# A change to a kernel

A Trainium2 kernel in Tile. Each change is traced through the code before it is run; then its result is given, and at the end why.

## The inputs

From the reference program:

~~~python
D_MODEL = 1024
BATCH = 1
SEQ = 512
DEPTH = 2
N_MEM = 256
D_FF = 2816
D_CONV = D_MODEL // 2
CONV_WIDTH = 31
D_SGU = D_MODEL - D_CONV
SGU_HEADS = 4
SGU_HEAD_DIM = D_SGU // SGU_HEADS
CHUNK = 128
POOL_WINDOWS = (2, 4, 8, 16)
POOL_GROUPS = len(POOL_WINDOWS)
POOL_GROUP_DIM = D_MODEL // POOL_GROUPS
XA_HEADS = 4
XA_HEAD_DIM = D_MODEL // XA_HEADS
N_EVEN = (DEPTH + 1) // 2
N_ODD = DEPTH // 2
EPS = 1e-6
kernel_name = "hybrid_conv_sgu_pool_macaron_xattn"
~~~

The reference program's inputs, by name, type and shape:

~~~text
x: float32 [1, 512, 1024]
mem: float32 [1, 256, 1024]
ffn1_pre_g: float32 [2, 1024]
ffn1_w_gu: float32 [2, 1024, 5632]
ffn1_w_down: float32 [2, 2816, 1024]
ffn1_post_g: float32 [2, 1024]
mix_pre_g: float32 [2, 1024]
mix_post_g: float32 [2, 1024]
ev_w_in: float32 [1, 1024, 2048]
ev_conv_w: float32 [1, 31, 512]
ev_conv_b: float32 [1, 512]
ev_conv_ln_g: float32 [1, 512]
ev_conv_ln_b: float32 [1, 512]
ev_sgu_ln_g: float32 [1, 512]
ev_sgu_ln_b: float32 [1, 512]
ev_sgu_w: float32 [1, 4, 128, 128]
ev_sgu_b: float32 [1, 4, 128]
ev_w_out: float32 [1, 1024, 1024]
od_w_in: float32 [1, 1024, 1024]
od_w_group: float32 [1, 4, 256, 256]
od_scale: float32 [1, 1024]
od_w_out: float32 [1, 1024, 1024]
xa_pre_g: float32 [2, 1024]
xa_mem_g: float32 [2, 1024]
xa_w_q: float32 [2, 1024, 1024]
xa_w_kv: float32 [2, 1024, 2048]
xa_w_o: float32 [2, 1024, 1024]
xa_post_g: float32 [2, 1024]
ffn2_pre_g: float32 [2, 1024]
ffn2_w_gu: float32 [2, 1024, 5632]
ffn2_w_down: float32 [2, 2816, 1024]
ffn2_post_g: float32 [2, 1024]
~~~

## The kernel

This version passes the check below.

~~~python
import concourse.bass as bass
from concourse import mybir
from concourse.masks import make_identity
F32 = mybir.dt.float32
F32R = mybir.dt.float32r
BF16 = mybir.dt.bfloat16
AF = mybir.ActivationFunctionType
ALU = mybir.AluOpType
P = 128
D = 1024
KD = D // P
SEQ = 512
NT = SEQ // P
DEPTH = 2
NMEM = 256
FF = 2816
NFF = FF // P
CONV = 31
DC = 512
HEADS = 4
WINDOWS = (2, 4, 8, 16)
EPS = 1e-6
N_S = 13
N_Q = 3
N_W = 5
TAIL = 8
WARM = 3
CUT = 4
def trunk_kernel(tc, x, mem, ffn1_pre_g, ffn1_w_gu, ffn1_w_down, ffn1_post_g,
                 mix_pre_g, mix_post_g,
                 ev_w_in, ev_conv_w, ev_conv_b, ev_conv_ln_g, ev_conv_ln_b,
                 ev_sgu_ln_g, ev_sgu_ln_b, ev_sgu_w, ev_sgu_b, ev_w_out,
                 od_w_in, od_w_group, od_scale, od_w_out,
                 xa_pre_g, xa_mem_g, xa_w_q, xa_w_kv, xa_w_o, xa_post_g,
                 ffn2_pre_g, ffn2_w_gu, ffn2_w_down, ffn2_post_g, out):
    from contextlib import ExitStack
    nc = tc.nc
    with ExitStack() as es:
        cst = es.enter_context(tc.tile_pool(name="cst", bufs=1))
        wp = es.enter_context(tc.tile_pool(name="wp", bufs=N_W))
        sp = es.enter_context(tc.tile_pool(name="sp", bufs=N_S))
        qp = es.enter_context(tc.tile_pool(name="qp", bufs=N_Q))
        gp = es.enter_context(tc.tile_pool(name="gp", bufs=1))
        tp = es.enter_context(tc.tile_pool(name="tp", bufs=2))
        sm = es.enter_context(tc.tile_pool(name="sm", bufs=32))
        pa = es.enter_context(tc.tile_pool(name="pa", bufs=4, space=bass.MemoryType.PSUM))
        pb = es.enter_context(tc.tile_pool(name="pb", bufs=2, space=bass.MemoryType.PSUM))
        dr = es.enter_context(tc.tile_pool(name="dr", bufs=1, space=bass.MemoryType.DRAM))
        pt = es.enter_context(tc.tile_pool(name="pt", bufs=2, space=bass.MemoryType.PSUM))
        h = cst.tile([P, NT, D], F32, name="h")
        ident = cst.tile([P, P], F32, name="ident")
        make_identity(nc, ident)
        nhalf = cst.tile([P, 1], F32, name="nhalf")
        nc.vector.memset(nhalf, -0.5)
        def big(dt=F32R, shape=(P, 4, SEQ)):
            return sp.tile(list(shape), dt, name="big", tag="big")
        def qt(shape, dt=F32):
            return qp.tile(list(shape), dt, name="q4", tag="q4")
        def small(n=1, tag=None):
            return sm.tile([P, n], F32, name=tag or "small", tag="small")
        def split(hi, lo, src):
            nc.scalar.copy(out=hi, in_=src)
            nc.vector.tensor_tensor(out=lo, in0=src, in1=hi.bitcast(F32), op=ALU.subtract)
        def mm3(ps, lhs, rhs, start, stop):
            nc.tensor.matmul(out=ps, lhsT=lhs[0], rhs=rhs[0], start=start, stop=False)
            nc.tensor.matmul(out=ps, lhsT=lhs[0], rhs=rhs[1], start=False, stop=False)
            nc.tensor.matmul(out=ps, lhsT=lhs[1], rhs=rhs[0], start=False, stop=stop)
        class Act:
            def __init__(self):
                self.tiles = {}
            def at(self, i):
                if i not in self.tiles:
                    self.tiles[i] = (big(), big())
                return self.tiles[i]
            def __call__(self, k, c0=0, c1=SEQ):
                hi, lo = self.at(k // 4)
                return hi[:, k % 4, c0:c1], lo[:, k % 4, c0:c1]
            def block(self, i, c0, c1):
                hi, lo = self.at(i)
                return hi[:, :, c0:c1], lo[:, :, c0:c1]
        def gain(g, tag):
            gb = gp.tile([P, D], F32, name=tag, tag=tag)
            nc.sync.dma_start(out=gb, in_=g.partition_broadcast(P))
            return gb
        def rsqrt(m, n=1):
            r = small(n, f"r{n}")
            nc.gpsimd.tensor_tensor(out=r, in0=m, in1=nhalf.broadcast_to([P, n]), op=ALU.pow)
            return r
        def rms_transpose(src, gb, dsts):
            xn = qt([P, D])
            ss = small(1, "ss")
            nc.scalar.activation(out=xn, in_=src, func=AF.Square, accum_out=ss)
            m = small(1, "m")
            nc.vector.tensor_scalar(out=m, in0=ss, scalar1=1.0 / D, scalar2=EPS,
                                    op0=ALU.mult, op1=ALU.add)
            r = rsqrt(m)
            nc.vector.scalar_tensor_tensor(out=xn, in0=src, scalar=r, in1=gb,
                                           op0=ALU.mult, op1=ALU.mult)
            def turn():
                for i in range(2):
                    tps = pt.tile([P, 4, P], F32, name="tps", tag="t")
                    for k in range(4):
                        nc.tensor.transpose(tps[:, k, :], xn[:, (4 * i + k) * P:(4 * i + k + 1) * P], ident)
                    split(dsts[i][0], dsts[i][1], tps)
            return turn
        class Prenorm:
            def __init__(self, g, w, c0s):
                self.gb = gain(g, "pre")
                self.x = Act()
                self.turns = []
                self.first = (w, c0s)
                self.ws = None
            def warm(self, raws=(None, None)):
                w, c0s = self.first
                self.ws = sum((w_fm(w, c0, raw) for c0, raw in zip(c0s, raws)), [])
            def tile(self, t):
                self.turns.append(rms_transpose(h[:, t, :], self.gb,
                                                [self.x.block(i, t * P, (t + 1) * P) for i in range(2)]))
            def turn(self):
                self.turns.pop(0)()
        class Finish:
            def __init__(self, l):
                self.l = l
            def tile(self, t):
                for c in (0, 512):
                    nc.sync.dma_start(out=out[0, t * P:(t + 1) * P, c:c + 512], in_=h[:, t, c:c + 512])
            def turn(self):
                pass
            def warm(self):
                pass
        def w_fm_load(w, c0, parts=1):
            raw = wp.tile([P, KD, 256], F32, name="raw", tag="raw", bufs=2)
            n = 256 // parts
            return raw, [lambda i=i: nc.sync.dma_start(
                out=raw[:, :, i * n:(i + 1) * n],
                in_=w[:, c0 + i * n:c0 + (i + 1) * n].rearrange("(k p) n -> p k n", p=P)) for i in range(parts)]
        def w_fm(w, c0, raw=None):
            if raw is None:
                raw, loads = w_fm_load(w, c0)
                loads[0]()
            us = []
            for u in range(2):
                hi = wp.tile([P, KD, P], F32R, name="whi", tag="whi")
                lo = wp.tile([P, KD, P], F32R, name="wlo", tag="wlo")
                split(hi, lo, raw[:, :, u * P:(u + 1) * P])
                us.append(lambda k, hi=hi, lo=lo: (hi[:, k, :], lo[:, k, :]))
            return us
        def w_tm(w, k0, nk, c0):
            raw = wp.tile([P, 4, 512], F32, name="raw", tag="raw", bufs=2)
            nc.sync.dma_start(out=raw[:, :nk, :],
                              in_=w[k0 * P:(k0 + nk) * P, c0:c0 + 512].rearrange("(k p) n -> p k n", p=P))
            us = []
            for u in range(0, nk, 2):
                hi = wp.tile([P, 2, 512], F32R, name="whi", tag="whi")
                lo = wp.tile([P, 2, 512], F32R, name="wlo", tag="wlo")
                split(hi, lo, raw[:, u:u + 2, :])
                us += [(hi[:, i, :], lo[:, i, :]) for i in range(2)]
            return us
        def fm_mm(ps, w, a, nk, c0=0, c1=SEQ):
            for k in range(nk):
                mm3(ps[:, c0:c1], w(k), a(k, c0, c1), k == 0, k == nk - 1)
        def psa():
            return pa.tile([P, 512], F32, name="psa", tag="a")
        def psb():
            return pb.tile([P, 512], F32, name="psb", tag="b")
        def fm_quad(ws, pre, first):
            a = pre.x
            ps = [psb(), psb(), psa(), psa()]
            if first:
                for c0 in (0, 256):
                    for i, (w, p_) in enumerate(zip(ws, ps)):
                        fm_mm(p_, w, a, KD, c0, c0 + 256)
                        if c0 == 0 and i in (0, 2):
                            pre.turn()
            else:
                for w, p_ in zip(ws, ps):
                    fm_mm(p_, w, a, KD)
            return ps
        def tm_part(accs, a, w, ks, c, first, last, ts=range(NT)):
            for k in ks:
                for t in ts:
                    mm3(accs[t], a(k, t * P, (t + 1) * P), w[k], k == first, k == last)
        def tm_out(a, w, k_order, post_g, nxt, macaron=False, part=None, k_base=0):
            gb = gain(post_g, "post")
            f = part
            last = isinstance(nxt, Finish)
            if f is None:
                fg = big(F32)
            scale = (4.0 if macaron else 1.0)
            ms = [None] * NT
            n = len(k_order)
            groups = [k_order[i:i + 4] for i in range(0, n, 4)]
            for c in range(2):
                accs = [psa() for _ in range(NT)]
                wk = {}
                tail = []
                for g in groups:
                    for k, u in zip(sorted(g), w_tm(w, k_base + min(g), len(g), c * 512)):
                        wk[k] = u
                    for k in g:
                        if c == 1 and k_order.index(k) >= n - TAIL:
                            tail.append(k)
                        else:
                            tm_part(accs, a, wk, [k], c, k_order[0], k_order[-1])
                for t in range(NT):
                    if tail:
                        cut = CUT if t == 3 else len(tail)
                        tm_part(accs, a, wk, tail[:cut], c, k_order[0], k_order[-1], [t])
                        if t >= 2:
                            nxt.turn()
                        tm_part(accs, a, wk, tail[cut:], c, k_order[0], k_order[-1], [t])
                        if t == WARM:
                            nxt.warm()
                    cs = slice(c * 512, (c + 1) * 512)
                    ss = small(1, "pss")
                    sq = tp.tile([P, 512], BF16, name="sq", tag="sq", bufs=1)
                    if f is not None:
                        dst = f[t // 2][:, t % 2, cs]
                        nc.vector.tensor_tensor(out=dst, in0=accs[t], in1=dst, op=ALU.add)
                        nc.scalar.activation(out=sq, in_=dst, func=AF.Square, accum_out=ss)
                        nc.vector.tensor_tensor(out=dst, in0=dst, in1=gb[:, cs], op=ALU.mult)
                    else:
                        dst = fg[:, t, :] if c == 0 else tp.tile([P, 512], F32, name="tmp", tag="tmp")
                        nc.scalar.activation(out=sq, in_=accs[t], func=AF.Square, accum_out=ss)
                        nc.vector.tensor_tensor(out=dst, in0=accs[t], in1=gb[:, cs], op=ALU.mult)
                    if c == 0:
                        m0 = small(1, "m0")
                        nc.vector.tensor_scalar(out=m0, in0=ss, scalar1=scale / D, scalar2=scale * EPS,
                                                op0=ALU.mult, op1=ALU.add)
                        ms[t] = m0
                        continue
                    m = small(1, "m")
                    nc.vector.scalar_tensor_tensor(out=m, in0=ss, scalar=scale / D, in1=ms[t],
                                                   op0=ALU.mult, op1=ALU.add)
                    r = rsqrt(m)
                    if f is not None and not last:
                        nc.vector.scalar_tensor_tensor(out=h[:, t, :], in0=f[t // 2][:, t % 2, :], scalar=r,
                                                       in1=h[:, t, :], op0=ALU.mult, op1=ALU.add)
                    else:
                        half0 = fg[:, t, :] if f is None else f[t // 2][:, t % 2, 0:512]
                        for src, s_ in ((half0, slice(0, 512)), (dst, slice(512, 1024))):
                            nc.vector.scalar_tensor_tensor(out=h[:, t, s_], in0=src, scalar=r,
                                                           in1=h[:, t, s_], op0=ALU.mult, op1=ALU.add)
                    nxt.tile(t)
        def ffn(pre, w_gu, w_down, post_g, nxt):
            f = None
            for j0, j1 in ((0, 12), (12, NFF)):
                if j0 and not memory:
                    memory.extend(mem_norm())
                hid = Act()
                for j in range(j0, j1, 2):
                    ws = pre.ws if j == 0 else w_fm(w_gu, j * P) + w_fm(w_gu, FF + j * P)
                    ps = fm_quad([ws[0], ws[2], ws[1], ws[3]], pre, j == 0)
                    for i in range(2):
                        s_ = tp.tile([P, 512], F32, name="tmp", tag="tmp")
                        nc.scalar.activation(out=s_, in_=ps[2 * i], func=AF.Silu)
                        nc.vector.tensor_tensor(out=s_, in0=ps[2 * i + 1], in1=s_, op=ALU.mult)
                        hi, lo = hid(j - j0 + i)
                        split(hi, lo, s_)
                if j0 == 0:
                    f = [big(F32, (P, 2, D)) for _ in range(2)]
                    for c in range(2):
                        accs = [psa() for _ in range(NT)]
                        for k0 in range(0, j1, 4):
                            wk = dict(zip(range(k0, k0 + 4), w_tm(w_down, k0, 4, c * 512)))
                            tm_part(accs, hid, wk, range(k0, k0 + 4), c, 0, j1 - 1)
                        for t in range(NT):
                            nc.scalar.copy(out=f[t // 2][:, t % 2, c * 512:(c + 1) * 512], in_=accs[t])
                else:
                    nx = nxt()
                    tm_out(hid, w_down, list(range(j1 - j0)), post_g, nx, macaron=True, part=f, k_base=j0)
            return nx
        spilled = {}
        memory = []
        def columns(rows, n):
            ps = pt.tile([P, 4, P], F32, name="tps", tag="t")
            nc.tensor.transpose(ps[:, 0, :n], rows[:n, :], ident[:n, :n])
            return ps[:, 0, :n]
        def mem_norm():
            rows = qt([P, P])
            for l in range(DEPTH):
                nc.sync.dma_start(out=rows[l * KD:(l + 1) * KD, :],
                                  in_=xa_mem_g[l].rearrange("(k p) -> k p", p=P))
            mg = cst.tile([P, DEPTH * KD], F32, name="mg")
            nc.vector.tensor_copy(mg, columns(rows, DEPTH * KD))
            mt = big(F32, (P, KD, NMEM))
            for t in range(2):
                xn = qt([P, D])
                mm = qt([P, D])
                nc.sync.dma_start(out=mm, in_=mem[0, t * P:(t + 1) * P, :])
                ss = small(1, "ss")
                nc.scalar.activation(out=xn, in_=mm, func=AF.Square, accum_out=ss)
                m = small(1, "m")
                nc.vector.tensor_scalar(out=m, in0=ss, scalar1=1.0 / D, scalar2=EPS,
                                        op0=ALU.mult, op1=ALU.add)
                r = rsqrt(m)
                nc.scalar.activation(out=xn, in_=mm, func=AF.Copy, scale=r)
                for i in range(2):
                    tps = pt.tile([P, 4, P], F32, name="tps", tag="t")
                    for k in range(4):
                        nc.tensor.transpose(tps[:, k, :], xn[:, (4 * i + k) * P:(4 * i + k + 1) * P], ident)
                    nc.scalar.copy(out=mt[:, 4 * i:4 * i + 4, t * P:(t + 1) * P], in_=tps)
            return mt, mg
        def mem_gain(l):
            mt, mg = memory
            hi = big(F32R, (P, KD, NMEM))
            lo = big(F32R, (P, KD, NMEM))
            for k in range(KD):
                g = mg[:, l * KD + k:l * KD + k + 1]
                nc.scalar.activation(out=hi[:, k, :], in_=mt[:, k, :], func=AF.Copy, scale=g)
                nc.vector.scalar_tensor_tensor(out=lo[:, k, :], in0=mt[:, k, :], scalar=g,
                                               in1=hi[:, k, :].bitcast(F32), op0=ALU.mult, op1=ALU.subtract)
            return hi, lo
        def kv_k(l, mx):
            kh = big(F32R, (P, KD, NMEM))
            kl = big(F32R, (P, KD, NMEM))
            for j in range(0, KD, 2):
                ws = w_fm(xa_w_kv[l], j * P)
                ps = psb().rearrange("p (a b) -> p a b", a=2)
                for i in range(2):
                    for k in range(KD):
                        mm3(ps[:, i, :], ws[i](k), (mx[0][:, k, :], mx[1][:, k, :]), k == 0, k == KD - 1)
                split(kh[:, j:j + 2, :], kl[:, j:j + 2, :], ps)
            return kh, kl
        def kv_v(l, mx):
            vh = big(F32R, (P, 2, D))
            vl = big(F32R, (P, 2, D))
            for c in range(2):
                ps = [psb(), psb()]
                for k0 in (0, 4):
                    us = w_tm(xa_w_kv[l], k0, 4, D + c * 512)
                    for i, u in enumerate(us):
                        k = k0 + i
                        for t in range(2):
                            cs = slice(t * P, (t + 1) * P)
                            mm3(ps[t], (mx[0][:, k, cs], mx[1][:, k, cs]), u, k == 0, k == KD - 1)
                for t in range(2):
                    split(vh[:, t, c * 512:(c + 1) * 512], vl[:, t, c * 512:(c + 1) * 512], ps[t])
            return vh, vl
        def kv_put(l, i, tiles):
            for j, t_ in enumerate(tiles):
                d_ = dr.tile([P, 2048], F32R, name=f"kv{l}_{i + j}")
                nc.gpsimd.dma_start(out=d_, in_=t_.rearrange("p a b -> p (a b)"))
                spilled[l, i + j] = d_
        def kv_get(l):
            got = []
            for i in range(4):
                t_ = big(F32R, (P, KD, NMEM) if i < 2 else (P, 2, D))
                nc.gpsimd.dma_start(out=t_.rearrange("p a b -> p (a b)"), in_=spilled[l, i])
                got.append(t_)
            return tuple(got)
        def layer_stats(src):
            st = small(6, "st")
            nc.vector.bn_stats(out=st, in_=src)
            mv = small(2, "mv")
            nc.vector.bn_aggr(out=mv, in_=st)
            m = small(1, "m")
            nc.vector.tensor_scalar(out=m, in0=mv[:, 1:2], scalar1=EPS, scalar2=None, op0=ALU.add)
            return mv[:, 0:1], rsqrt(m)
        def standardise(dst, src):
            mu, r = layer_stats(src)
            nb = small(1, "nb")
            nc.vector.tensor_scalar(out=nb, in0=mu, scalar1=r, scalar2=-1.0, op0=ALU.mult, op1=ALU.mult)
            nc.scalar.activation(out=dst, in_=src, func=AF.Identity, scale=r, bias=nb)
        def even(pre, l, e, post_g, nxt):
            a = pre.x
            rows = qt([P, DC])
            nc.sync.dma_start(out=rows[0:CONV, :], in_=ev_conv_w[e])
            nc.sync.dma_start(out=rows[CONV:CONV + 1, :], in_=ev_conv_b[e:e + 1, :])
            nc.sync.dma_start(out=rows[CONV + 1:CONV + 2, :], in_=ev_conv_ln_g[e:e + 1, :])
            nc.sync.dma_start(out=rows[CONV + 2:CONV + 3, :], in_=ev_conv_ln_b[e:e + 1, :])
            wsp = qt([P, 4, P])
            nc.sync.dma_start(out=wsp, in_=ev_sgu_w[e].rearrange("h t s -> t h s"))
            nc.gpsimd.affine_select(out=wsp, in_=wsp, pattern=[[0, 4], [-1, P]], compare_op=ALU.is_ge,
                                    fill=0.0, base=0, channel_multiplier=1)
            bsb = cst.tile([P, 4, P], F32, name="bsb")
            nc.sync.dma_start(out=bsb.rearrange("p h t -> p (h t)"),
                              in_=ev_sgu_b[e].rearrange("h t -> (h t)").partition_broadcast(P))
            NR = CONV + 3
            par = cst.tile([P, 4, NR], F32, name="par")
            wst = cst.tile([P, 4, P], F32, name="wst")
            def turn_params():
                pps = pt.tile([P, 4, P], F32, name="tps", tag="t")
                for c in range(4):
                    nc.tensor.transpose(pps[:, c, :NR], rows[:NR, c * P:(c + 1) * P], ident[:NR, :NR])
                nc.vector.tensor_copy(par, pps[:, :, :NR])
                wps = pt.tile([P, 4, P], F32, name="tps", tag="t")
                for hd in range(4):
                    nc.tensor.transpose(wps[:, hd, :], wsp[:, hd, :], ident)
                nc.vector.tensor_copy(wst, wps)
            w_in = ev_w_in[e]
            z = big(F32)
            acc = big(F32)
            def taps(c0):
                for s_ in range(1, CONV):
                    for c in (c0, c0 + 1):
                        nc.vector.scalar_tensor_tensor(
                            out=acc[:, c, s_:], in0=z[:, c, :SEQ - s_],
                            scalar=par[:, c, CONV - 1 - s_:CONV - s_], in1=acc[:, c, s_:],
                            op0=ALU.mult, op1=ALU.add)
            for c in (0, 2):
                ws = w_fm(w_in, c * P) + w_fm(w_in, DC + c * P) if c else pre.ws
                ps = fm_quad([ws[0], ws[2], ws[1], ws[3]], pre, c == 0)
                if c == 0:
                    turn_params()
                for i in range(2):
                    nc.scalar.activation(out=z[:, c + i, :], in_=ps[2 * i + 1], func=AF.Sigmoid)
                    zc = z[:, c + i, :]
                    nc.vector.tensor_tensor(out=zc, in0=ps[2 * i], in1=zc, op=ALU.mult)
                    nc.scalar.activation(out=acc[:, c + i, :], in_=zc, func=AF.Identity,
                                         scale=par[:, c + i, CONV - 1:CONV],
                                         bias=par[:, c + i, CONV:CONV + 1])
            v = big(F32)
            lgb = qt([P, 2, DC])
            nc.sync.dma_start(out=lgb[:, 0, :], in_=ev_sgu_ln_g[e].partition_broadcast(P))
            nc.sync.dma_start(out=lgb[:, 1, :], in_=ev_sgu_ln_b[e].partition_broadcast(P))
            accs = [psa() for _ in range(NT)]
            for k0 in (0, 4):
                wk = dict(zip(range(k0, k0 + 4), w_tm(w_in, k0, 4, 3 * DC)))
                tm_part(accs, a, wk, range(k0, k0 + 4), 0, 0, KD - 1)
            for t in range(NT):
                nc.scalar.activation(out=v[:, t, :], in_=accs[t], func=AF.Gelu)
            for t in range(NT):
                standardise(v[:, t, :], v[:, t, :])
                nc.gpsimd.tensor_tensor(out=v[:, t, :], in0=v[:, t, :], in1=lgb[:, 0, :], op=ALU.mult)
                nc.gpsimd.tensor_tensor(out=v[:, t, :], in0=v[:, t, :], in1=lgb[:, 1, :], op=ALU.add)
            u = big(F32)
            for c in (0, 2):
                wu = w_fm(w_in, 2 * DC + c * P)
                for i in range(2):
                    ps = psb()
                    fm_mm(ps, wu[i], a, KD)
                    nc.scalar.activation(out=u[:, c + i, :], in_=ps, func=AF.Gelu)
            y = Act()
            mx = mem_gain(l)
            kv = kv_k(l, mx)
            for hd in range(4):
                ps = psb()
                for t in range(NT):
                    nc.tensor.matmul(out=ps[:, t * P:(t + 1) * P], lhsT=v[:, t, hd * P:(hd + 1) * P],
                                     rhs=wst[:, hd, :], start=True, stop=True)
                m_ = tp.tile([P, 512], F32, name="tmp", tag="tmp")
                nc.vector.tensor_tensor(out=m_.rearrange("p (n t) -> p n t", n=4),
                                        in0=ps.rearrange("p (n t) -> p n t", n=4),
                                        in1=bsb[:, hd:hd + 1, :].broadcast_to([P, 4, P]), op=ALU.add)
                nc.gpsimd.tensor_tensor(out=m_, in0=m_, in1=u[:, hd, :], op=ALU.mult)
                hi, lo = y(4 + hd)
                split(hi, lo, m_)
            kv += kv_v(l, mx)
            for l1 in range(l + 1, DEPTH):
                mx = mem_gain(l1)
                kv_put(l1, 0, kv_k(l1, mx))
                kv_put(l1, 2, kv_v(l1, mx))
            for c in (0, 2):
                taps(c)
            for t in range(NT):
                cps = pt.tile([P, 4, P], F32, name="tps", tag="t")
                for c in range(4):
                    nc.tensor.transpose(cps[:, c, :], acc[:, c, t * P:(t + 1) * P], ident)
                cf = cps.rearrange("p c n -> p (c n)")
                zn = tp.tile([P, 512], F32, name="tmp", tag="tmp")
                standardise(zn, cf)
                cps = pt.tile([P, 4, P], F32, name="tps", tag="t")
                for c in range(4):
                    nc.tensor.transpose(cps[:, c, :], zn[:, c * P:(c + 1) * P], ident)
                for c in range(4):
                    nc.scalar.activation(out=z[:, c, t * P:(t + 1) * P], in_=cps[:, c, :], func=AF.Silu,
                                         scale=par[:, c, CONV + 1:CONV + 2], bias=par[:, c, CONV + 2:CONV + 3])
                zt = z[:, :, t * P:(t + 1) * P]
                hi, lo = y.block(0, t * P, (t + 1) * P)
                split(hi, lo, zt)
            nx = nxt()
            tm_out(y, ev_w_out[e], [4, 5, 6, 7, 0, 1, 2, 3], post_g, nx)
            return nx, kv
        def odd(pre, l, o, post_g, nxt):
            a = pre.x
            rec = cst.tile([P, 16], F32, name="rec")
            for i in range(15):
                nc.vector.memset(rec[:, i:i + 1], 1.0 / (i + 1))
            rows = qt([P, P])
            nc.sync.dma_start(out=rows[0:KD, :], in_=od_scale[o].rearrange("(k p) -> k p", p=P))
            scl = cst.tile([P, KD], F32, name="scl")
            nc.vector.tensor_copy(scl, columns(rows, KD))
            y = Act()
            ds = {}
            def pool(g):
                w = WINDOWS[g]
                pp = big(F32)
                p_ = pp[:, 0:2, :]
                for i in range(2):
                    nc.scalar.copy(out=pp[:, i, :], in_=pss[g][i])
                cur, other = p_, [pp[:, 2:4, :], qt([P, 2, SEQ])]
                st = 1
                n = 0
                while st < w:
                    dst = other[n % 2]
                    nc.vector.tensor_copy(dst[:, :, :st], cur[:, :, :st])
                    nc.vector.tensor_tensor(out=dst[:, :, st:], in0=cur[:, :, st:], in1=cur[:, :, :SEQ - st],
                                            op=ALU.add)
                    cur = dst
                    st *= 2
                    n += 1
                nc.vector.tensor_tensor(out=cur[:, :, :w - 1], in0=cur[:, :, :w - 1],
                                        in1=rec[:, None, :w - 1].broadcast_to([P, 2, w - 1]), op=ALU.mult)
                nc.vector.tensor_tensor(out=cur[:, :, :w - 1], in0=cur[:, :, :w - 1],
                                        in1=p_[:, :, :w - 1], op=ALU.subtract)
                nc.vector.scalar_tensor_tensor(out=cur[:, :, w - 1:], in0=cur[:, :, w - 1:], scalar=1.0 / w,
                                               in1=p_[:, :, w - 1:], op0=ALU.mult, op1=ALU.subtract)
                d = big()
                split(d[:, 0:2, :], d[:, 2:4, :], cur)
                ds[g] = d
            q_ = fm_quad(pre.ws, pre, True)
            pss = {3: q_[:2], 2: q_[2:], 1: [psa(), psa()]}
            for g in (1, 0):
                ws = w_fm(od_w_in[o], g * 256)
                if g == 0:
                    pss[0] = [psb(), psb()]
                for i in range(2):
                    fm_mm(pss[g][i], ws[i], a, KD)
                pool(g + 2)
            pool(1)
            pool(0)
            graw = wp.tile([P, 4, 2, 256], F32, name="raw", tag="raw", bufs=2)
            nc.sync.dma_start(out=graw, in_=od_w_group[o].rearrange("g (k p) n -> p g k n", p=P))
            for half in (1, 0):
                ghi = wp.tile([P, 2, 2, 256], F32R, name="whi", tag="whi")
                glo = wp.tile([P, 2, 2, 256], F32R, name="wlo", tag="wlo")
                split(ghi, glo, graw[:, 2 * half:2 * half + 2])
                for g in (2 * half + 1, 2 * half):
                    gi = g % 2
                    for j in range(2):
                        ps = psb()
                        for k in range(2):
                            cs = slice(j * P, (j + 1) * P)
                            mm3(ps, (ghi[:, gi, k, cs], glo[:, gi, k, cs]),
                                (ds[g][:, k, :], ds[g][:, 2 + k, :]), k == 0, k == 1)
                        hi, lo = y(2 * g + j)
                        sc = scl[:, 2 * g + j:2 * g + j + 1]
                        nc.scalar.activation(out=hi, in_=ps, func=AF.Copy, scale=sc)
                        nc.vector.scalar_tensor_tensor(out=lo, in0=ps, scalar=sc, in1=hi.bitcast(F32),
                                                       op0=ALU.mult, op1=ALU.subtract)
            nx = nxt()
            tm_out(y, od_w_out[o], [6, 7, 4, 5, 2, 3, 0, 1], post_g, nx)
            kv = kv_get(l)
            return nx, kv
        def xattn(pre, w_q, kv, w_o, post_g, nxt):
            a = pre.x
            q = Act()
            kk, vv = kv[:2], kv[2:]
            probs = {}
            def scores(hd):
                pr = probs[hd] = qt([P, NT, NMEM])
                for t0 in (0, 2):
                    ps = psb().rearrange("p (a b) -> p a b", a=2)
                    for i in range(2):
                        t = t0 + i
                        for k in range(2):
                            kt = 2 * hd + k
                            mm3(ps[:, i, :], q(kt, t * P, (t + 1) * P),
                                (kk[0][:, kt, :], kk[1][:, kt, :]), k == 0, k == 1)
                    mx = small(2, "mx")
                    nc.vector.tensor_reduce(out=mx, in_=ps, axis=mybir.AxisListType.X, op=ALU.max)
                    nc.vector.tensor_scalar(out=mx, in0=mx, scalar1=-1.0 / 16, scalar2=None, op0=ALU.mult)
                    sums = small(2, "sums")
                    for i in range(2):
                        nc.scalar.activation(out=pr[:, t0 + i, :], in_=ps[:, i, :], func=AF.Exp,
                                             scale=1.0 / 16, bias=mx[:, i:i + 1], accum_out=sums[:, i:i + 1])
                    nc.vector.reciprocal(out=sums, in_=sums)
                    for i in range(2):
                        nc.vector.tensor_scalar(out=pr[:, t0 + i, :], in0=pr[:, t0 + i, :],
                                                scalar1=sums[:, i:i + 1], scalar2=None, op0=ALU.mult)
            for hd in (0, 2):
                ws = w_fm(w_q, hd * 256) + w_fm(w_q, (hd + 1) * 256) if hd else pre.ws
                for i, ps in enumerate(fm_quad(ws, pre, hd == 0)):
                    hi, lo = q(2 * hd + i)
                    split(hi, lo, ps)
                scores(hd)
                if hd == 0:
                    scores(1)
            def attend_t(hd):
                pr = probs[hd]
                for mt in range(2):
                    tps = pt.tile([P, 4, P], F32, name="tps", tag="t")
                    for t in range(NT):
                        nc.tensor.transpose(tps[:, t, :], pr[:, t, mt * P:(mt + 1) * P], ident)
                    hi, lo = a(2 * hd + mt)
                    split(hi, lo, tps.rearrange("p t n -> p (t n)"))
            def attend_v(hd):
                for j in range(2):
                    ps = psb()
                    for mt in range(2):
                        cs = slice(hd * 256 + j * P, hd * 256 + (j + 1) * P)
                        mm3(ps, (vv[0][:, mt, cs], vv[1][:, mt, cs]), a(2 * hd + mt), mt == 0, mt == 1)
                    hi, lo = q(2 * hd + j)
                    split(hi, lo, ps)
            attend_t(0)
            scores(3)
            for hd in range(HEADS):
                if hd:
                    attend_t(hd)
                attend_v(hd)
            nx = nxt()
            tm_out(q, w_o, list(range(8)), post_g, nx)
            return nx
        def load_x(t):
            nc.sync.dma_start(out=h[:, t, :], in_=x[0, t * P:(t + 1) * P, :])
        def pre_ffn(g, w):
            return Prenorm(g, w, (0, FF))
        def pre_mix(l):
            if l % 2 == 0:
                return Prenorm(mix_pre_g[l], ev_w_in[l // 2], (0, DC))
            return Prenorm(mix_pre_g[l], od_w_in[l // 2], (3 * 256, 2 * 256))
        def after(l):
            return pre_ffn(ffn1_pre_g[l + 1], ffn1_w_gu[l + 1]) if l + 1 < DEPTH else Finish(l)
        load_x(0)
        pre = pre_ffn(ffn1_pre_g[0], ffn1_w_gu[0])
        load_x(1)
        raw_g, load_g = w_fm_load(ffn1_w_gu[0], 0, 2)
        raw_u, load_u = w_fm_load(ffn1_w_gu[0], FF, 2)
        load_g[0]()
        load_u[0]()
        load_x(2)
        load_x(3)
        load_g[1]()
        load_u[1]()
        for t in range(NT):
            pre.tile(t)
            if t == 1:
                pre.warm((raw_g, raw_u))
        for t in range(2):
            pre.turn()
        for l in range(DEPTH):
            pre = ffn(pre, ffn1_w_gu[l], ffn1_w_down[l], ffn1_post_g[l], lambda: pre_mix(l))
            pre, kv = (even if l % 2 == 0 else odd)(
                pre, l, l // 2, mix_post_g[l], lambda: Prenorm(xa_pre_g[l], xa_w_q[l], (0, 256)))
            pre = xattn(pre, xa_w_q[l], kv, xa_w_o[l], xa_post_g[l],
                        lambda: pre_ffn(ffn2_pre_g[l], ffn2_w_gu[l]))
            pre = ffn(pre, ffn2_w_gu[l], ffn2_w_down[l], ffn2_post_g[l], lambda: after(l))
_INS = ['x', 'mem', 'ffn1_pre_g', 'ffn1_w_gu', 'ffn1_w_down', 'ffn1_post_g', 'mix_pre_g', 'mix_post_g',
        'ev_w_in', 'ev_conv_w', 'ev_conv_b', 'ev_conv_ln_g', 'ev_conv_ln_b', 'ev_sgu_ln_g', 'ev_sgu_ln_b',
        'ev_sgu_w', 'ev_sgu_b', 'ev_w_out', 'od_w_in', 'od_w_group', 'od_scale', 'od_w_out',
        'xa_pre_g', 'xa_mem_g', 'xa_w_q', 'xa_w_kv', 'xa_w_o', 'xa_post_g',
        'ffn2_pre_g', 'ffn2_w_gu', 'ffn2_w_down', 'ffn2_post_g']
_OUTS = [((1, 512, 1024), 'float32')]
def kernel(**inputs):
    import numpy as _np
    import concourse.bacc as _bacc
    import concourse.tile as _tile
    from concourse import mybir as _mybir
    from concourse.bass_utils import run_bass_kernel_spmd as _run
    nc = _bacc.Bacc("TRN2", target_bir_lowering=False, num_devices=1)
    arrays, args = {}, []
    for name in _INS:
        a = _np.ascontiguousarray(inputs[name])
        arrays[f"in_{name}_dram"] = a
        args.append(nc.dram_tensor(f"in_{name}_dram", a.shape, _mybir.dt.from_np(a.dtype), kind="ExternalInput").ap())
    for i, (shape, dtype) in enumerate(_OUTS):
        dt = _mybir.dt.from_np(_np.dtype(dtype))
        args.append(nc.dram_tensor(f"out_{i}_dram", shape, dt, kind="ExternalOutput").ap())
    with _tile.TileContext(nc) as tc:
        trunk_kernel(tc, *args)
    r = _run(nc, [arrays], core_ids=[0])
    got = tuple(r.results[0][f"out_{i}_dram"] for i in range(len(_OUTS)))
    return got[0]
~~~

## The check

Each version is built for the chip and then run in the instruction-level simulator with its race detector on. The run must end, and the outputs must be finite and agree with the reference within bounds. A version can fail by a data race, a semaphore race, a deadlock, NaN or inf, wrong values, a read of memory that it has not written, or a refusal by the build. The simulator fills memory that was never written with NaN and refuses most reads of bytes that still belong to an earlier tile. Tile gives a tile its slot at its first write; tiles of one tag take their slots in the order in which the code first writes them, while other ready work may be reordered; a deadlock over slots is found when the kernel is built.

## Change 1, to the kernel above

~~~diff
--- before.py
+++ after.py
@@ -322,6 +322,27 @@
                         mm3(ps[:, i, :], ws[i](k), (mx[0][:, k, :], mx[1][:, k, :]), k == 0, k == KD - 1)
                 split(kh[:, j:j + 2, :], kl[:, j:j + 2, :], ps)
             return kh, kl
+        def kv_v32(l):
+            mt, mg = memory
+            mx = big(F32, (P, KD, NMEM))
+            for k in range(KD):
+                nc.scalar.activation(out=mx[:, k, :], in_=mt[:, k, :], func=AF.Copy,
+                                     scale=mg[:, l * KD + k:l * KD + k + 1])
+            vh = big(F32R, (P, 2, D))
+            vl = big(F32R, (P, 2, D))
+            for c in range(2):
+                ps = [psb(), psb()]
+                for k0 in (0, 4):
+                    raw = wp.tile([P, 4, 512], F32, name="raw", tag="raw", bufs=2)
+                    nc.sync.dma_start(out=raw, in_=xa_w_kv[l][k0 * P:(k0 + 4) * P, D + c * 512:D + (c + 1) * 512]
+                                      .rearrange("(k p) n -> p k n", p=P))
+                    for k in range(k0, k0 + 4):
+                        for t in range(2):
+                            nc.tensor.matmul(out=ps[t], lhsT=mx[:, k, t * P:(t + 1) * P], rhs=raw[:, k - k0, :],
+                                             start=k == 0, stop=k == KD - 1)
+                for t in range(2):
+                    split(vh[:, t, c * 512:(c + 1) * 512], vl[:, t, c * 512:(c + 1) * 512], ps[t])
+            return vh, vl
         def kv_v(l, mx):
             vh = big(F32R, (P, 2, D))
             vl = big(F32R, (P, 2, D))
@@ -450,7 +471,7 @@
             for l1 in range(l + 1, DEPTH):
                 mx = mem_gain(l1)
                 kv_put(l1, 0, kv_k(l1, mx))
-                kv_put(l1, 2, kv_v(l1, mx))
+                kv_put(l1, 2, kv_v32(l1))
             for c in (0, 2):
                 taps(c)
             for t in range(NT):
@@ -471,7 +492,7 @@
                 split(hi, lo, zt)
             nx = nxt()
             tm_out(y, ev_w_out[e], [4, 5, 6, 7, 0, 1, 2, 3], post_g, nx)
-            return nx, kv
+            return nx, lambda: kv
         def odd(pre, l, o, post_g, nxt):
             a = pre.x
             rec = cst.tile([P, 16], F32, name="rec")
@@ -518,8 +539,6 @@
                 for i in range(2):
                     fm_mm(pss[g][i], ws[i], a, KD)
                 pool(g + 2)
-            pool(1)
-            pool(0)
             graw = wp.tile([P, 4, 2, 256], F32, name="raw", tag="raw", bufs=2)
             nc.sync.dma_start(out=graw, in_=od_w_group[o].rearrange("g (k p) n -> p g k n", p=P))
             for half in (1, 0):
@@ -527,6 +546,8 @@
                 glo = wp.tile([P, 2, 2, 256], F32R, name="wlo", tag="wlo")
                 split(ghi, glo, graw[:, 2 * half:2 * half + 2])
                 for g in (2 * half + 1, 2 * half):
+                    if half == 0:
+                        pool(g)
                     gi = g % 2
                     for j in range(2):
                         ps = psb()
@@ -541,12 +562,10 @@
                                                        op0=ALU.mult, op1=ALU.subtract)
             nx = nxt()
             tm_out(y, od_w_out[o], [6, 7, 4, 5, 2, 3, 0, 1], post_g, nx)
-            kv = kv_get(l)
-            return nx, kv
+            return nx, lambda: kv_get(l)
         def xattn(pre, w_q, kv, w_o, post_g, nxt):
             a = pre.x
             q = Act()
-            kk, vv = kv[:2], kv[2:]
             probs = {}
             def scores(hd):
                 pr = probs[hd] = qt([P, NT, NMEM])
@@ -571,7 +590,11 @@
                                                 scalar1=sums[:, i:i + 1], scalar2=None, op0=ALU.mult)
             for hd in (0, 2):
                 ws = w_fm(w_q, hd * 256) + w_fm(w_q, (hd + 1) * 256) if hd else pre.ws
-                for i, ps in enumerate(fm_quad(ws, pre, hd == 0)):
+                quad = fm_quad(ws, pre, hd == 0)
+                if hd == 0:
+                    kv = kv()
+                    kk, vv = kv[:2], kv[2:]
+                for i, ps in enumerate(quad):
                     hi, lo = q(2 * hd + i)
                     split(hi, lo, ps)
                 scores(hd)
@@ -613,8 +636,8 @@
         def after(l):
             return pre_ffn(ffn1_pre_g[l + 1], ffn1_w_gu[l + 1]) if l + 1 < DEPTH else Finish(l)
         load_x(0)
+        load_x(1)
         pre = pre_ffn(ffn1_pre_g[0], ffn1_w_gu[0])
-        load_x(1)
         raw_g, load_g = w_fm_load(ffn1_w_gu[0], 0, 2)
         raw_u, load_u = w_fm_load(ffn1_w_gu[0], FF, 2)
         load_g[0]()
~~~

### Trace

1. The diff, hunk by hunk.
   - `kv_v32(l)` is new: an F32 `mx` plus F32R `vh`, `vl` (tag `big`), `raw` (tag `raw`, 2 slots), two `psb()` tiles, and single fp32 matmuls.
   - `even` calls `kv_put(l1, 2, kv_v32(l1))` and returns `lambda: kv`.
   - `odd` drops `pool(1)` and `pool(0)` before `graw`, and calls `pool(g)` inside the group loop when `half == 0`. Tags touched: `big`, `q4`, PSUM `a` and `b`.
   - `odd` returns `lambda: kv_get(l)`. `xattn` calls `kv()` after its first `fm_quad`.
   - `load_x(1)` moves ahead of the gain load of the first prenorm.

2. Operands of `kv_v32`. `mx[:, k, t*P:(t+1)*P]` is [128,128] F32 and `raw[:, k-k0, :]` is [128,512] F32, so the output is [128,512] fp32, 2 KiB, one bank. The PSUM page allows one bank per matmul output. For c=0 the weight columns are 1024 to 1535, for c=1 they are 1536 to 2047; rows are k0=0 to 511 and k0=4, 512 to 1023. `raw` is filled whole by the DMA before k=k0 reads it. Both operands are F32, so no rounded format is mixed in.

3. Values of `kv_v32`. Does each accumulation start and end once? k=0 has `start=True`, k=1 to 6 neither, k=7 `stop=True`. `ps[0]` and `ps[1]` are separate banks, so one group's clear of the written-bits cannot reach the other. Contraction k pairs partition block k of `mt` with weight rows k*128 and on. `mg[:, l*KD+k]` for l=1 is columns 8 to 15, all produced by `mem_norm` from 16 rows. `split` then writes each half of `vh` and `vl`, so 2048 columns are complete before `kv_put` stores them. This is the same product without the hi/lo split.

4. `big` slots around `kv_v32` (13 slots). Live after layer 0's `kv_v`: `mt`, `z`, `acc`, `kh`, `kl`, `vh`, `vl`, and the second `y` pair, 9 tiles. `mem_gain(1)` makes 11 and `kv_k` 13. The new `mx` needs a slot: the gain pair is last read by `kv_k`'s matmuls and the stored keys by their DMAs, all traced earlier. None of those depends on `mx`. `vh` and `vl` follow in the same way.

5. The deferred `kv`. In `even` the lambda returns tiles that are already written. In `odd`, `kv_get(1)` now follows the first quad's matmuls in `xattn`. Are `kk` and `vv` bound before use? `scores(0)` comes after `kk, vv = kv[:2], kv[2:]`, and the closures look the names up at call time. Slots: `pre.x` 4, old `y` 4 and `fg` 1 leave 4 for the loads even before `y` is released; the later `q` takes 4 from `y`'s slots once `tm_out` has read them. The two reads of `spilled[1, i]` in DRAM come after `kv_put` in the traced program, and dependencies are tracked. It closes.

6. `load_x(1)`: it writes `h[:, 1, :]`, disjoint from the gain buffer. Only the issue order of two independent loads changes.

7. PSUM of `odd`. Tag `b` has 2 slots, tag `a` has 4. `fm_quad` returns `ps = [psb(), psb(), psa(), psa()]`.
   - `pss[3]` holds both `b` slots, `pss[2]` two `a` slots, `pss[1]` the other two.
   - g=1: matmuls fill `pss[1]`; `pool(3)` copies `pss[3]` out through `nc.scalar.copy(out=pp[:, i, :], in_=pss[g][i])` and frees both `b` slots.
   - g=0: `pss[0] = [psb(), psb()]` is filled by `fm_mm` and holds both `b` slots; `pool(2)` frees two `a` slots.
   In the earlier version `pool(1)` and `pool(0)` came next, and the two copies in `pool(0)` freed tag `b` before the group matmuls.

8. Now the group loop. half=1, g=3, j=0: `if half == 0` is false, and `ps = psb()` is first written by `mm3(ps, (ghi[:, gi, k, cs], ...`. It needs a `b` slot. Both belong to `pss[0]`, whose only readers are the copies in `pool(0)`. That call is reached at half=0, g=0, after g=3, g=2 and g=1, which first-write six `psb()` tiles before it.

9. Could the `pool(0)` copies be scheduled ahead as other ready work? Their destination is `pp = big(F32)`, a first write under tag `big`. In code order the first writes of `big` after `pool(2)` are:
   - `y(6)`'s hi tile, at g=3, j=0, by `nc.scalar.activation(out=hi, in_=ps, func=AF.Copy, scale=sc)`;
   - its lo tile;
   - `pp` and `d` of `pool(1)`;
   - `y(2)`'s pair, at g=1;
   - only then `pp` of `pool(0)`.
   Tiles of one tag take slots in that order. So `pool(0)`'s `pp` waits for `y(6)`'s hi to be written, however many of the 13 slots are free.

10. Closing the chain: hi of `y(6)` needs `ps` of g=3, j=0; `ps` needs a `b` slot; a `b` slot needs the copies from `pss[0]`; those need `pp` of `pool(0)`; that needs hi of `y(6)` first. No other instruction releases `pss[0]`, and a free `a` slot does not serve tag `b`. The cycle exists for any timing, since it rests on slot counts and on the order of first writes.

11. `pool(1)` is not the trouble: `pss[1]` sits in tag `a`, and the group loop asks for no `a` tile before `tm_out`. The values of the moved pools would be the same, as `ds[1]` and `ds[0]` are each made before their own matmuls. `odd` runs for l=1 because DEPTH is 2, so the code is traced.

12. Weighing: `kv_v32`, the deferred `kv` and the load order all close. The moved `pool(0)` leaves both `b` banks occupied while earlier code asks for a third tile. The forecast is a slot deadlock, found when the kernel is built, before any numbers are produced.

Verdict before the run: it deadlocks (chance of passing: 3 in 100).

### Result

The version deadlocked.

~~~text
DeadlockException: Deadlock detected!
Tile post_12112 (needed by I-12113, InstDMACopy from kernel.py::83) is waiting for a slot of tag 'post' (without tag= or offset=, a tile's tag is its name) of pool 'gp' (bufs=1); all of that tag's slots are held by post_11035.
Tile pre_12110 (needed by I-12111, InstDMACopy from kernel.py::83) is waiting for a slot of tag 'pre' (without tag= or offset=, a tile's tag is its name) of pool 'gp' (bufs=1); all of that tag's slots are held by pre_11033.
Tile raw_11196 (needed by I-11197, InstDMACopy from kernel.py::150) is waiting for a slot of tag 'raw' (without tag= or offset=, a tile's tag is its name) of pool 'wp' (bufs=2); all of that tag's slots are held by raw_11100, raw_11186.
Tile psb_10927 (needed by I-10928, InstMatmult from kernel.py::65) is waiting for a slot of tag 'b' of pool 'pb' (bufs=2); all of that tag's slots are held by psb_10855, psb_10856.
Tile whi_11106 (needed by I-11108, InstTensorCopy from kernel.py::62) is waiting for a slot of tag 'whi' (without tag= or offset=, a tile's tag is its name) of pool 'wp' (bufs=5); all of that tag's slots are held by whi_10923, whi_10965, whi_11044, whi_11048, whi_11102.
If the tiles on a line above must be live at the same time, raise bufs= for their tag or give some of them another tag.
  line 683, in kernel: with _tile.TileContext(nc) as tc:
~~~

## Trying a fix

Steps 8 to 10 found this fault: psb_10927 is the group loop's third tile of tag 'b', and psb_10855 and psb_10856 are pss[0], waiting for the moved pool(0). A repair must spare tag 'b' there; tag 'a' has two slots freed by pool(2), so both pools stay deferred.

~~~diff
--- before.py
+++ after.py
@@ -551,5 +551,5 @@
                     gi = g % 2
                     for j in range(2):
-                        ps = psb()
+                        ps = psa()
                         for k in range(2):
                             cs = slice(j * P, (j + 1) * P)
~~~

The group matmuls now take the two 'a' slots that pool(2) empties, while pss[1] holds the other two until pool(1) and pss[0] keeps tag 'b' until pool(0). Each group tile is evacuated into y, whose first writes precede those pools' big tiles, so the cycle opens. The new risk is tag 'a' before tm_out takes four, but all are free by then. Slots for kv_v32 and the late kv_get, hidden until now, count to 13 at most. Chance of passing: 85 in 100.

The patched version passed the check.

The patch cures the fault: both pools stay late and the build orders the kernel; it was not run on a chip. No part of the change is lost, but `tm_out`'s banks now queue behind the group tiles. psb_10927 is the loop's first `b` tile, third only after `pss[0]`. "must spare" is too strong: a `pool(0)` ahead of the group loop would also serve. "whose first writes precede those pools' big tiles" fails for `y(2)`'s pair, which follows `pool(1)`'s. "hidden until now" fails for `kv_v32`: in the deadlocked build `pss[0]` already held both `b` slots, so the four `b` tiles of `kv_v32`, which come earlier in that tag, had been written and released.

## Why change 1 failed

The deciding rule comes from the stated check: tiles of one tag are first written in code order. A copy out of PSUM whose destination is a new `big` tile therefore cannot run ahead of earlier `big` tiles, and its PSUM slots stay held until then. Before the change, `pool(1)` and `pool(0)` stood ahead of the group loop, so both banks of `pss[0]` were emptied first.

On a chip. The build stops while the instructions are being ordered, so no program exists and nothing reaches a chip.

The trace in hindsight. Steps 8 to 10 decided it.

Step 5 is false in one count: "The two reads of `spilled[1, i]`". `kv_get` runs `for i in range(4)`, so there are four reads, matching the four tiles that the two `kv_put` calls for l1=1 store.

The patched version leaves `kv_v32`, the deferred `kv` and the moved `load_x(1)` as the change made them and passes, so for the simulator the doubts of steps 2 to 6 are settled for the version as a whole. No second fault showed.

To carry over. When a call that empties tiles, in PSUM or SBUF, is moved later, count the tiles of that tag first written before it against the tag's slots, and check whether the copy's destination must queue behind tiles of its own tag that depend on them.
